# A change to a kernel

A Trainium2 kernel in raw Bass. Each change is traced through the code before it is run; then its result is given, and at the end why.

## The inputs

From the reference program:

~~~python
D_MODEL = 1024
BATCH = 1
SEQ = 512
DEPTH = 2
D_MIX = D_MODEL
POOL_WINDOWS = (2, 4, 8, 16)
POOL_GROUPS = len(POOL_WINDOWS)
POOL_WIDTH = D_MIX // 4
POOL_CH = POOL_WIDTH // POOL_GROUPS
SG_HEADS = 4
SG_WIDTH = D_MIX // 4
SG_DIM = SG_WIDTH // SG_HEADS
SG_CHUNK = 128
MLA_HEADS = 8
MLA_WIDTH = D_MIX - POOL_WIDTH - SG_WIDTH
V_DIM = MLA_WIDTH // MLA_HEADS
QK_NOPE = 64
QK_ROPE = 32
Q_LORA = D_MODEL // 4
KV_LORA = D_MODEL // 8
ROPE_THETA = 10000.0
Q_BLOCK = 128
ATTN_SCALE = (QK_NOPE + QK_ROPE) ** -0.5
IN_SPLITS = (POOL_WIDTH,
             POOL_WIDTH + SG_WIDTH,
             POOL_WIDTH + 2 * SG_WIDTH,
             POOL_WIDTH + 2 * SG_WIDTH + Q_LORA,
             POOL_WIDTH + 2 * SG_WIDTH + Q_LORA + KV_LORA)
N_IN = POOL_WIDTH + 2 * SG_WIDTH + Q_LORA + KV_LORA + QK_ROPE
N_EXPERTS = 64
TOP_K = 8
N_EXPERT_GROUPS = 8
TOPK_GROUPS = 4
EXPERT_FF = D_MODEL // 4
SHARED_FF = EXPERT_FF
ROUTED_SCALE = 2.5
EXPERT_BLOCK = 128
EPS = 1e-6
~~~

The reference program's inputs, by name, type and shape:

~~~text
x: float32 [1, 512, 1024]
c: float32 [1, 1024]
positions: int32 [1, 512]
w_ada: float32 [2, 1024, 6144]
b_ada: float32 [2, 6144]
w_in: float32 [2, 1024, 1184]
w_pool: float32 [2, 4, 64, 64]
pool_scale: float32 [2, 256]
w_spatial: float32 [2, 4, 128, 128]
b_spatial: float32 [2, 4, 128]
g_q: float32 [2, 256]
w_uq: float32 [2, 256, 768]
g_kv: float32 [2, 128]
w_ukv: float32 [2, 128, 1024]
w_out: float32 [2, 1024, 1024]
w_router: float32 [2, 1024, 64]
router_bias: float32 [2, 64]
w_gate: float32 [2, 64, 1024, 256]
w_up: float32 [2, 64, 1024, 256]
w_down: float32 [2, 64, 256, 1024]
ws_gate: float32 [2, 1024, 256]
ws_up: float32 [2, 1024, 256]
ws_down: float32 [2, 256, 1024]
final_gain: float32 [1024]
~~~

## The kernel

This version passes the check below. Parts that the changes do not touch are left out, as marked.

~~~python
from contextlib import ExitStack
import numpy as np
import concourse.bass as bass
from concourse import mybir
ALU = mybir.AluOpType
ACT = mybir.ActivationFunctionType
AX = mybir.AxisListType.X
F32 = mybir.dt.float32
F32R = mybir.dt.float32r
BF16 = mybir.dt.bfloat16
I32 = mybir.dt.int32
U32 = mybir.dt.uint32
P = 128
D = 1024
DC = D // P
T = 512
TJ = T // P
# ... lines 18 to 27 left out
E, TOPK, NG, PER_G, TOPG = 64, 8, 8, 8, 4
FF = 256
# ... lines 30 to 44 left out
def lay_constants():
# ... lines 46 to 55 left out
    put("ident", np.eye(P))
# ... lines 57 to 61 left out
    for g, w in enumerate(WINDOWS):
# ... lines 63 to 106 left out
def trunk(nc, ins, out, scratch):
# ... lines 108 to 110 left out
    with stack:
# ... lines 112 to 115 left out
        def sem(name):
            return stack.enter_context(nc.semaphore(name))
# ... lines 118 to 125 left out
        ident, ones = cst("ident"), cst("ones")
# ... lines 127 to 131 left out
        hT, hT_r = sb_both(stack, "hT", [P, DC, T])
# ... lines 133 to 138 left out
        bank = [stack.enter_context(nc.psum_tensor(f"bank{i}", [P, 512], F32)) for i in range(8)]
# ... lines 140 to 164 left out
        with start_block as block:
            @block.sync
            def _(sp):
                sp.dma_start(hT[:, 0, :].bitcast(I32), positions.to_broadcast([P, T])).then_inc(s_start, 16)
# ... lines 169 to 177 left out
            def _(dve):
# ... lines 179 to 184 left out
                link(dve.tensor_copy(identb[:], ident))
                link(dve.tensor_copy(causalb[:], cst("causal")))
                ang, turns, red = hT[:, 1, :], hT[:, 2, :], hT[:, 3, :]
                link(dve.tensor_copy(red, hT[:, 0, :].bitcast(I32)))
# ... lines 189 to 252 left out
def mixer(nc, ins, l, v):
    const, cst, x, mod, cos, sin, h, hT, mixT, stat, bank, dram = (
        v[k] for k in "const cst x mod cos sin h hT mixT stat bank dram".split())
    ident, ones, identb, causalb = v["ident"], v["ones"], v["identb"], v["causalb"]
# ... lines 257 to 259 left out
    with ExitStack() as stack:
        def sb(name, shape, dt=F32):
            return stack.enter_context(nc.sbuf_tensor(name, shape, dt))
# ... lines 263 to 293 left out
        v_att = hT[:, 0:4, :].rearrange("p j (h d) -> p j h d", h=HEADS)
        probs = h[:].rearrange("p a (b n) -> p (a b) n", b=2)
        probsT = hT[:, 4:8, :]
# ... lines 297 to 331 left out
        with nc.Block() as block:
            @block.sync
            def _(sp):
# ... lines 335 to 343 left out
                for g, cols in enumerate((slice(COL_CQ, NIN), slice(0, COL_CQ))):
# ... lines 345 to 368 left out
            def _(pool):
# ... lines 370 to 375 left out
                for n, c in enumerate(CHUNKS):
# ... lines 377 to 391 left out
            def _(act):
# ... lines 393 to 428 left out
                for j in range(TJ):
                    act.wait_ge(s_vatt, j + 1)
                    act.activation(hT[:, j, :], bank[4 + j % 2][:], ACT.Copy).then_inc(s_vatte, 1)
# ... lines 432 to 497 left out
            def _(dve):
# ... lines 499 to 527 left out
                def turned_lo(j):
                    dve.wait_ge(s_hT_hi, j + 1)
                    for b in range(2):
                        i = dve.tensor_tensor(hT_r[:, 4 * b:4 * b + 4, j * P:j * P + P], bank[2 * j + b][:].rearrange("p (c t) -> p c t", c=4),
                                              hT_hi[b][:, :, j * P:j * P + P].bitcast(F32), ALU.subtract)
                    i.then_inc(s_hT, 1)
                for j in range(TJ):
                    normed(j)
                for j in range(TJ):
                    turned_lo(j)
                for n, c in enumerate(CHUNKS):
# ... lines 539 to 632 left out
            def _(pe):
# ... lines 634 to 637 left out
                for j in range(TJ):
                    pe.wait_ge(s_h, j + 1)
                    for c in range(DC):
                        i = pe.transpose(bank[2 * j + c // 4][:, (c % 4) * P:(c % 4) * P + P], h[:, j % 2, c:D:DC], ident)
                    i.then_inc(s_hTps, 1)
                def product(to, left, right, passes=((0, 0), (1, 0), (0, 1))):
                    for n, c in enumerate(CHUNKS):
# ... lines 645 to 666 left out
                for b, col in enumerate((COL_CQ, COL_CQ + P, COL_CKV)):
# ... lines 668 to 670 left out
                for b, col in enumerate((COL_CQ, COL_CQ + P, COL_CKV)):
# ... lines 672 to 687 left out
                for hd in range(SGH):
                    i = pe.transpose(bank[7][:, hd * P:hd * P + P], w_sp[:, hd, :], ident)
# ... lines 690 to 719 left out
                for m in range(2):
                    pe.wait_ge(s_biased, m + 1)
                    for j in range(TJ):
                        i = pe.transpose(bank[m][:, j * P:j * P + P], gated[:, j, 2 * m:2 * m + 2, :].rearrange("p h d -> p (h d)"), ident)
# ... lines 724 to 748 left out
                def turn(n):
# ... lines 750 to 752 left out
                    for k in range(i + 1):
                        ins_ = pe.transpose(bank[5][:, k * P:k * P + P], probs[:, n % 4, k * P:k * P + P], ident)
# ... lines 755 to 798 left out
def experts(nc, ins, l, v):
    cst, x, mod, h, hT, mixT, stat, bank, dram = (v[k] for k in "cst x mod h hT mixT stat bank dram".split())
    ident, ones, cum_pairs = v["ident"], v["ones"], v["cum_pairs"]
    h2_dram, y_dram, gathered_dma, scattered_dma = v["h2_dram"], v["y_dram"], v["gathered_dma"], v["scattered_dma"]
    SHIFT2, SCALE2, GATE2 = 3, 4, 5
    with ExitStack() as stack:
        def sb(name, shape, dt=F32):
            return stack.enter_context(nc.sbuf_tensor(name, shape, dt))
# ... lines 807 to 810 left out
        raw_gu = [sb(f"raw_gu{i}", [P, 2, DC, FF]) for i in range(2)]
        raw_d = [sb(f"raw_d{i}", [P, 2, D]) for i in range(2)] + [x[:, 0:2, :]]
        pair_gu = [hT[:].rearrange("p a n -> p (a n)").rearrange("p (k c f) -> p k c f", k=2, c=DC),
# ... lines 814 to 824 left out
        with ExitStack() as early:
            def sbe(name, shape):
                return early.enter_context(nc.sbuf_tensor(name, shape, F32))
            ws_g, ws_u, ws_d = sbe("ws_g", [P, DC, FF]), sbe("ws_u", [P, DC, FF]), sbe("ws_d", [P, 2, D])
# ... lines 829 to 835 left out
            act_sT, act_s, sil_s = sbe("act_sT", [P, 2, P]), sbe("act_s", [P, TJ, FF]), sbe("sil_s", [P, FF])
        both_hi = [v["sb_both"](stack, f"w_hi{n}", [P, 4, 2, FF]) for n in "ab"]
        hi_d, hi_d_r = v["sb_both"](stack, "w_hid", [P, 2, D])
        w_hi = [t for _, t in both_hi] + [hi_d_r]
        both_lo = [v["sb_both"](stack, f"w_lo{n}", [P, 4, 2, FF]) for n in "ab"]
# ... lines 841 to 849 left out
        act_b, sil_b = mod[:, SCALE2, 512:512 + FF], mod[:, SCALE2, 512 + FF:1024]
# ... lines 851 to 854 left out
        s_logit, s_score, s_M, s_MT, s_MTe, s_ranks, s_ranked = (sem(n) for n in "s_logit s_score s_M s_MT s_MTe s_ranks s_ranked".split())
        s_count, s_nb, s_cum, s_cume, s_tab, s_table = (sem(n) for n in "s_count s_nb s_cum s_cume s_tab s_table".split())
        s_sgu, s_ssil, s_sact, s_sT, s_sTe, s_sdown, s_sx = (sem(n) for n in "s_sgu s_ssil s_sact s_sT s_sTe s_sdown s_sx".split())
        y_part = [plain[:].rearrange("p c g f -> p (c g f)").rearrange("p (k n) -> p k n", k=2) for plain, _ in both_hi + both_lo]
        room = [raw_gu[0][:].rearrange("p g c f -> p (g c f)"), raw_gu[1][:].rearrange("p g c f -> p (g c f)"), hT[:].rearrange("p a n -> p (a n)")]
# ... lines 860 to 884 left out
        def begin():
            return group_steps(0, 0, 0, 0, 0, ((0, 0), (0, 1)))
# ... lines 887 to 905 left out
        def steps(eng, step):
            more, spare, group = spares(eng)
            def go(todo, then, prev, closed):
                known = todo + then + [None, None]
                for i, s in enumerate(todo):
                    step(s, known[i - 1] if i else prev, known[i + 1], known[i + 2], closed and i == len(todo) - 1)
            go(begin(), spare(0), None, True)
# ... lines 913 to 924 left out
        with nc.Block() as block:
            @block.sync
            def _(sp):
                sp.dma_start(w_router[:], dram("w_router", l).rearrange("o (p c) e -> p (o c) e", c=DC)).then_inc(s_w, 16)
                sp.dma_start(bias[:], dram("router_bias", l).to_broadcast([P, E])).then_inc(s_w, 16)
                sp.dma_start(ws_g[:], dram("ws_gate", l).rearrange("o (p c) f -> p (o c) f", c=DC)).then_inc(d_ws, 16)
                sp.dma_start(ws_u[:], dram("ws_up", l).rearrange("o (p c) f -> p (o c) f", c=DC)).then_inc(d_ws, 16)
                sp.dma_start(ws_d[:], dram("ws_down", l).rearrange("o (p c) n -> p (o c) n", c=2)).then_inc(d_ws, 16)
                def leading(s, k):
                    at = (bass.ds(l, 1), slice(s.side, s.side + 1))
                    if k == 0:
                        for i, w in enumerate((wg, wu)):
# ... lines 937 to 939 left out
                one, two, both = begin()
# ... lines 941 to 947 left out
                def load_one(s, k, sooner=0):
                    at = (bass.ds(l, 1), bass.ds(expert_of(sp, s.col), 1))
                    if k == 0:
                        wait(sp, lo[1], s.order - 1)
                        for i, w in enumerate((wg, wu)):
                            sp.dma_start(raw_gu[s.side][:, i], w[at].rearrange("a b (p c) f -> p (a b c) f", c=DC)).then_inc(raw_gu_in[s.side], 16)
                    else:
                        wait(sp, lo[2], s.order - sooner)
                        if s.down_at == 1:
                            sp.wait_ge(s_down, begin()[2].n + 1)
# ... lines 958 to 960 left out
                def load_two(s, last, i, k):
                    at = (bass.ds(l, 1), bass.ds(expert_of(sp, s.col + i), 1))
                    if k == 0:
                        if last is None and i == 0:
                            sp.wait_ge(s_sgu, TJ)
# ... lines 966 to 969 left out
                        for j, w in enumerate((wg, wu)):
# ... lines 971 to 1039 left out
            def _(pool):
# ... lines 1041 to 1070 left out
                    pool.wait_ge(s_sidx, s.n + 1)
                    pool.wait_ge(s_yout, s.n + 1)
                    pool.nop().then_inc(s_started, 1)
                    by_rows(s, lambda rows: pool.indirect_dma_start(
                        out=y_dram, in_=yb[s.par][0:rows], in_offset=None,
                        out_offset=bass.IndirectOffsetOnAxis(ap=sidx[s.par][0:rows, 0:1].bitcast(U32), axis=0),
                        bounds_check=bound_y, oob_is_err=False).then_inc(scattered_dma[s.par], 16))
                def scattered(half, par):
                    pool.wait_ge(scattered_dma[par], (before + half) * 16)
                    pool.nop().then_inc(s_scattered, 1)
                gather(begin()[0])
                gather(begin()[1])
                gathered(begin()[0])
                def step(s, prev, next_, after, closed):
                    if next_ is not None:
                        gathered(next_)
                    if after is not None:
                        gather(after)
                    if isinstance(s.n, int) and s.n < 2:
                        pool.nop().then_inc(s_scattered, 1)
                    else:
                        scattered(s.half, s.par)
                    if prev is not None:
                        scatter(prev)
                    if closed:
                        scatter(s)
                end = steps(pool, step)
                scattered(end, 0)
                scattered(end, 1)
                pool.reg_add(cum_pairs, cum_pairs, pool.to_reg(end))
            @block.scalar
            def _(act):
                for j in range(TJ):
                    act.wait_ge(s_hTps, j + 1)
                    for b in range(2):
                        i = act.activation(hT[:, 4 * b:4 * b + 4, j * P:j * P + P],
                                           bank[2 * (j % 2) + b][:].rearrange("p (c t) -> p c t", c=4), ACT.Copy)
# ... lines 1108 to 1117 stand in the diff
                    act.activation(act_sT[:], bank[5][:, 0:2 * P].rearrange("p (c t) -> p c t", c=2), ACT.Copy).then_inc(s_sTe, 1)
                def part_hi(k, s):
                    if k < 2:
                        act.wait_ge(raw_gu_in[s.side], (s.order - s.side) * 16 + 32)
                        act.activation(w_hi[k][:].rearrange("p c g f -> p g c f"), raw_gu[s.side][:, :, 4 * k:4 * k + 4, :], ACT.Copy).then_inc(hi[k], 1)
                    else:
                        act.wait_ge(raw_d_in[s.down_at], s.down_load * 16 + 16)
                        act.activation(w_hi[2][:], raw_d[s.down_at][:], ACT.Copy).then_inc(hi[2], 1)
                def turned(s):
                    act.wait_ge(s_turn, s.n + 1)
                    wait(act, s_gu, s.n)
                    for b in range(2):
                        i = act.activation((hbT_hi if s.kind == "one" else hbT)[:, 4 * b:4 * b + 4, :],
                                           bank_t[b][:].rearrange("p (c t) -> p c t", c=4), ACT.Copy)
                    i.then_inc(s_hb_hi, 1)
                def y_out(s):
                    act.wait_ge(s_down, s.n + 1)
                    act.wait_ge(s_scattered, s.n + 1)
# ... lines 1136 to 1148 stand in the diff
                    if alone:
                        part_hi(2, s)
                    if split:
                        if s.kind == "one":
                            act.wait_ge(s_gu_half, s.order + 1)
                            part_hi(0, next_)
                    if s.kind == "one" and prev is None and not closed:
                        act.wait_ge(s_gu_half, s.order + 1)
                        part_hi(2, s)
                    act.wait_ge(s_gu, s.n + 1)
                    wait(act, s_act, s.n)
                    act.activation(sil_b, bank_g[s.par][:, 0:FF], ACT.Silu).then_inc(s_sil, 1)
                    if split and s.kind == "one":
                        part_hi(1, next_)
                    if split and s.kind == "two":
                        part_hi(0, next_)
                    if next_ is not None and not alone:
                        turned(next_)
                    if split and s.kind == "two":
                        part_hi(1, next_)
                    if prev is not None:
                        y_out(prev)
                    for one in downs(s, prev, next_, closed):
                        part_hi(2, one)
                    act.wait_ge(s_actT, s.n + 1)
                    act.activation((actT_hi if s.kind == "one" else actT)[:], bank_a[:, 0:2 * P].rearrange("p (c t) -> p c t", c=2), ACT.Copy).then_inc(s_aT_hi, 1)
                    if alone:
                        turned(next_)
                    if closed:
                        y_out(s)
                steps(act, step)
                with act.If(l < DEPTH - 1):
                    v["first_out"](act, s_first).then_inc(s_moved, 1)
                    act.wait_ge(s_moved, 1)
                for j in range(TJ):
                    act.wait_ge(s_xout, j + 1)
# ... lines 1185 to 1188 left out
            def _(dve):
# ... lines 1190 to 1198 left out
                def shared_act(j):
                    dve.wait_ge(s_ssil, j + 1)
                    dve.tensor_tensor(act_s[:, j, :], bank[j % 2][:, FF:2 * FF], sil_s[:], ALU.mult).then_inc(s_sact, 1)
                def shared_sum(j):
                    for b in range(2):
                        dve.wait_ge(s_sdown, 2 * j + b + 1)
                        link(dve.tensor_tensor(shared_y[:, b, :], bank_s[b][:], mod[:, GATE2, 512 * b:512 * b + 512], ALU.mult))
                        dve.tensor_tensor(x[:, j, 512 * b:512 * b + 512], x[:, j, 512 * b:512 * b + 512], shared_y[:, b, :], ALU.add).then_inc(s_sx, 1)
                score, sel_score, junk, chosen, weight, left = (rt[:, k] for k in range(6))
# ... lines 1208 to 1210 left out
                dve.wait_ge(s_score, 1)
                dve.wait_ge(s_w, 32)
                link(dve.tensor_tensor(sel_score, score, bias[:].unsqueeze(1).to_broadcast([P, TJ, E]), ALU.add))
                for j in range(TJ):
                    for g in range(NG):
                        i = dve.max(top[:, j * NG + g, :], sel_score[:, j, g * PER_G:g * PER_G + PER_G])
                link(i)
                group = small[:, 0:TJ * NG].rearrange("p (j g) -> p j g", j=TJ)
                link(dve.tensor_tensor(small[:, 0:TJ * NG], top[:, :, 0], top[:, :, 1], ALU.add))
                better, ties = junk, left
                this = group.unsqueeze(3).to_broadcast(grouped)
                for j in range(TJ):
                    this, other = group[:, j, :].unsqueeze(2).to_broadcast([P, NG, NG]), group[:, j, :].unsqueeze(1).to_broadcast([P, NG, NG])
                    dve.tensor_tensor(by_group(better)[:, j], other, this, ALU.is_gt)
                    i = dve.tensor_tensor(by_group(ties)[:, j], other, this, ALU.is_equal)
                link(i)
                link(dve.tensor_tensor(ties, ties, cst("lower_group").unsqueeze(1).to_broadcast([P, TJ, E]), ALU.mult))
                link(dve.tensor_tensor(better, better, ties, ALU.add))
                keep = small[:, 32:64].rearrange("p (j g) -> p j g", j=TJ)
                link(dve.tensor_reduce(small[:, 32:64], better.rearrange("p j (g e) -> p (j g) e", g=NG), AX, ALU.add))
                link(dve.tensor_scalar(small[:, 32:64], small[:, 32:64], float(TOPG), None, ALU.is_lt))
                link(dve.tensor_scalar(small[:, 0:32], small[:, 32:64], -MASKED, MASKED, ALU.mult, ALU.add))
                def spread(a):
                    return a.rearrange("p (q o) -> p q o", o=1).to_broadcast([P, TJ * NG, PER_G])
                flat = [a.rearrange("p j (g e) -> p (j g) e", g=NG) for a in (sel_score, left)]
                link(dve.tensor_tensor(flat[0], flat[0], spread(small[:, 32:64]), ALU.mult))
                link(dve.tensor_tensor(flat[0], flat[0], spread(small[:, 0:32]), ALU.add))
                for j in range(TJ):
                    link(dve.max(top[:, j, :], sel_score[:, j, :]))
                    i = dve.match_replace(out=left[:, j, :], in_to_replace=top[:, j, :], in_values=sel_score[:, j, :], imm_value=TAKEN)
                link(i)
                dve.tensor_scalar(chosen, left, (TAKEN + MASKED) / 2, None, ALU.is_lt).then_inc(s_M, 1)
                dve.wait_ge(s_M, 1)
                link(dve.tensor_tensor(weight, score, chosen, ALU.mult))
                link(dve.tensor_reduce(small[:, 0:TJ], weight, AX, ALU.add))
                link(dve.reciprocal(small[:, 4:8], small[:, 0:TJ]))
# ... lines 1247 to 1253 stand in the diff
                dve.tensor_scalar(key, n_, float(E), cst("tie", E), ALU.mult, ALU.add)
                link(dve.scalar_tensor_tensor(out=cnt[0:E, 1, 0:E], in0=bank[5][0:E, 320:320 + E], scalar=float(E), in1=cst("ties", E), op0=ALU.mult, op1=ALU.add))
                link(dve.tensor_scalar(cnt[0:E, 2, 0:E], cnt[0:E, 1, 0:E], key, None, ALU.is_gt))
                link(dve.tensor_reduce(pos, cnt[0:E, 2, 0:E], AX, ALU.add))
                link(dve.tensor_scalar(wide, pos, float(E // 2), float(LANE), ALU.is_lt, ALU.mult))
                link(dve.scalar_tensor_tensor(out=over, in0=n_, scalar=-float(LANE), in1=wide, op0=ALU.add, op1=ALU.subtract))
                link(dve.tensor_scalar(small[0:E, 8:12], cst("steps", E), over, None, ALU.is_lt))
                dve.tensor_reduce(small[0:E, 12:13], small[0:E, 8:12], AX, ALU.add).then_inc(s_nb, 1)
                dve.tensor_scalar(cnt[0:E, 1, 0:NTAB], cst("place", E), pos, None, ALU.is_equal)
                dve.wait_ge(s_nb, 1)
                dve.wait_ge(s_MT, 1)
                dve.tensor_copy(chosenT[0:E], bank[7][0:E, :].rearrange("p (j t) -> p j t", j=TJ)).then_inc(s_MTe, 1)
                dve.wait_ge(s_cum, 1)
                link(dve.tensor_copy(small[0:E, 13:14], bank[5][0:E, 257:258]))
                link(dve.tensor_tensor(small[0:E, 15:16], small[0:E, 13:14], small[0:E, 12:13], ALU.subtract))
                dve.tensor_scalar(cnt[0:E, 2, 0:2 * MORE], cst("spare", E), small[0:E, 15:16], None, ALU.is_ge)
                dve.tensor_scalar(cnt[0:E, 2, 2 * MORE:4 * MORE], cst("spare", E), small[0:E, 13:14], None, ALU.is_ge)
                link(dve.scalar_tensor_tensor(out=small[0:E, 20:21], in0=small[0:E, 15:16], scalar=-float(P), in1=wide, op0=ALU.mult, op1=ALU.add))
                dve.tensor_scalar(cnt[0:E, 0, :], ones[0:E, :], small[0:E, 20:21], LANE - NOWHERE, ALU.mult, ALU.add)
                dve.tensor_tensor(cnt[0:E, 1, 4:FIRST], cnt[0:E, 2, 0:2 * MORE], cnt[0:E, 2, 2 * MORE:4 * MORE], ALU.subtract).then_inc(s_cume, 1)
                dve.wait_ge(s_ranks, 1)
                for j in range(TJ):
                    link(dve.tensor_tensor(junk[:, j, :], bank[6][:, j * E:j * E + E], chosen[:, j, :], ALU.mult))
                link(dve.tensor_scalar(left, chosen, -NO_SLOT, NO_SLOT, ALU.mult, ALU.add))
                link(dve.tensor_tensor(rank[:].rearrange("p e j -> p j e"), junk, left, ALU.add))
                dve.wait_ge(s_tab, 1)
                dve.tensor_copy(block_expert[:], bank[7][0:1, 0:NTAB])
                dve.memset(rank_off[:, FIRST:NTAB], 0.0)
                link(dve.tensor_tensor(rank_off[:, 4:FIRST], cst("spare_rank"), bank[7][:, 2 * P:2 * P + 2 * MORE], ALU.add))
                link(dve.tensor_tensor(cnt[0:1, 2, 0:NTAB], bank[7][0:1, P:P + NTAB], cst("lane_rows", 1), ALU.add))
                link(dve.tensor_tensor(cnt[0:1, 2, 4:FIRST], cnt[0:1, 2, 4:FIRST], rank_off[0:1, 4:FIRST], ALU.subtract))
                dve.tensor_scalar(block_rows[:], cnt[0:1, 2, 0:NTAB], 0.0, float(T), ALU.max, ALU.min)
                link(dve.tensor_copy(small[0:1, 21:22], bank[7][0:1, 3 * P:3 * P + 1]))
                link(dve.tensor_scalar(cnt[0:1, 0, 0:MORE], cst("even", 1), small[0:1, 21:22], None, ALU.is_lt))
                link(dve.tensor_reduce(small[0:1, 22:23], cnt[0:1, 0, 0:MORE], AX, ALU.add))
                dve.tensor_copy(more_pairs[:, 0:1], small[0:1, 22:23])
                link(dve.tensor_scalar(more_pairs[:, 1:2], small[0:1, 22:23], -2.0, float(FIRST), ALU.mult, ALU.add))
                dve.wait_ge(s_ranks, 2)
                for j in range(TJ):
                    dve.tensor_scalar(meta[:, j, :, 1], bank[4][:, j * E:j * E + E], float(T), cst("token")[:, j:j + 1], ALU.mult, ALU.add)
                    i = dve.tensor_scalar(meta[:, j, :, 0], chosen[:, j, :], 0.0, cst("token")[:, j:j + 1], ALU.mult, ALU.add)
                i.then_inc(s_table, 1)
                def select(s):
                    of = [expert_of(dve, s.col + k) for k in range(1 if s.kind == "one" else 2)]
                    wait(dve, s_list, s.n)
                    def match(e, at, by):
                        to, n = sel[:, :, at], at.stop - at.start
                        slots = cst("slots")[:, 0:n].unsqueeze(1).to_broadcast([P, TJ, n])
                        ranks = rank[:, bass.ds(e, 1), :].rearrange("p e j -> p (e j)").unsqueeze(2).to_broadcast([P, TJ, n])
                        if by is None:
                            return dve.tensor_tensor(to, slots, ranks, ALU.is_equal)
                        return dve.scalar_tensor_tensor(out=to, in0=slots, scalar=by, in1=ranks, op0=ALU.add, op1=ALU.is_equal)
                    if s.kind == "one":
                        match(of[0], slice(0, P), rank_off[:, bass.ds(s.col, 1)] if s.spare else None).then_inc(s_sel, 1)
                    else:
                        match(of[0], slice(0, LANE), None)
                        match(of[1], slice(LANE, P), None).then_inc(s_sel, 1)
                def listing(s):
                    dve.wait_ge(s_list, s.n + 1)
                    wait(dve, s_gathered, s.n - 1)
                    for at, k in ((slice(0, P), 0),) if s.kind == "one" else ((slice(0, LANE), 0), (slice(LANE, P), 3)):
                        dve.tensor_copy(listed[at, bass.ds(s.col, 1), :].rearrange("p b k -> p (b k)"), bank_l[at, k:k + 3])
                        i = dve.tensor_scalar(gidx[s.par][at], bank_l[at, k:k + 1], NO_SLOT, None, ALU.add)
                    i.then_inc(s_gidx, 1)
                def part_lo(k, s):
                    dve.wait_ge(hi[k], s.order + 1)
                    if k < 2:
                        dve.tensor_tensor(w_lo[k][:].rearrange("p c g f -> p g c f"), raw_gu[s.side][:, :, 4 * k:4 * k + 4, :],
                                          w_hi[k][:].bitcast(F32).rearrange("p c g f -> p g c f"), ALU.subtract).then_inc(lo[k], 1)
                    else:
                        dve.tensor_tensor(w_lo[2][:], raw_d[s.down_at][:], w_hi[2][:].bitcast(F32), ALU.subtract).then_inc(lo[2], 1)
                def turned_lo(s):
                    dve.wait_ge(s_hb_hi, s.n + 1)
                    for b in range(2):
                        i = dve.tensor_tensor(hbT_lo[:, 4 * b:4 * b + 4, :], bank_t[b][:].rearrange("p (c t) -> p c t", c=4),
# ... lines 1329 to 1345 stand in the diff
                    if after is not None:
                        select(after)
                    if alone:
                        part_lo(2, s)
                    if split and s.kind == "one":
                        part_lo(0, next_)
                    if s.kind == "one" and prev is None and not closed:
                        part_lo(2, s)
                    if after is not None:
                        listing(after)
                    dve.wait_ge(s_sil, s.n + 1)
                    wait(dve, s_actT, s.n)
                    dve.wait_ge(s_gidx, s.n + 1)
                    dve.scalar_tensor_tensor(out=act_b, in0=bank_g[s.par][:, FF:2 * FF], scalar=listed[:, bass.ds(s.col, 1), 2],
                                             in1=sil_b, op0=ALU.mult, op1=ALU.mult).then_inc(s_act, 1)
                    def act_lo():
                        dve.wait_ge(s_aT_hi, s.n + 1)
                        dve.tensor_tensor(actT_lo[:], bank_a[:, 0:2 * P].rearrange("p (c t) -> p c t", c=2), actT_hi[:].bitcast(F32), ALU.subtract).then_inc(s_aT_lo, 1)
                    if alone:
                        act_lo()
                    if split:
                        if s.kind == "two":
                            part_lo(0, next_)
                        turned_lo(next_)
                        part_lo(1, next_)
                    for one in downs(s, prev, next_, closed):
                        part_lo(2, one)
                    if s.kind == "one" and not alone:
                        act_lo()
                    dve.wait_ge(s_scattered, s.n + 1)
                    dve.tensor_scalar(sidx[s.par][:], listed[:, bass.ds(s.col, 1), 1], NO_SLOT, None, ALU.add).then_inc(s_sidx, 1)
                steps(dve, step)
                dve.wait_ge(d_x_back, 16)
                for j in range(TJ):
                    for k in range(4):
                        part = y_part[k]
                        dve.wait_ge(y_in[k], 16 * (j + 1))
                        if k == 0:
                            dve.tensor_tensor(yb[0], part[:, 0], part[:, 1], ALU.add).then_inc(s_ysum, 1)
                        else:
                            link(dve.tensor_tensor(yb[0], yb[0], part[:, 0], ALU.add))
                            dve.tensor_tensor(yb[0], yb[0], part[:, 1], ALU.add).then_inc(s_ysum, 1)
                        dve.wait_ge(s_ysum, 4 * j + k + 1)
                    link(dve.tensor_tensor(yb[0], yb[0], mod[:, GATE2, :], ALU.mult))
                    dve.tensor_tensor(x[:, j, :], x[:, j, :], yb[0], ALU.add).then_inc(s_xout, 1)
                    dve.wait_ge(s_xout, j + 1)
            @block.tensor
            def _(pe):
                def turn_tokens(j):
                    pe.wait_ge(s_h, j + 1)
                    wait(pe, s_hT, j - 1)
                    for c in range(DC):
                        i = pe.transpose(bank[2 * (j % 2) + c // 4][:, (c % 4) * P:(c % 4) * P + P], h2[j][:, c:D:DC], ident)
                    i.then_inc(s_hTps, 1)
                def logits(j):
                    pe.wait_ge(s_hT, j + 1)
                    for c in range(DC):
                        i = pe.matmul(bank[4][:, j * E:j * E + E], hT[:, c, j * P:j * P + P], w_router[:, c, :], start=c == 0, stop=c == DC - 1)
                    return i
                turn_tokens(0)
                pe.wait_ge(s_w, 32)
                for j in range(1, TJ):
# ... lines 1408 to 1419 stand in the diff
                    for c in range(2):
                        i = pe.transpose(bank[5][:, c * P:c * P + P], act_s[:, j, c:FF:2], ident)
                    i.then_inc(s_sT, 1)
                    pe.wait_ge(s_sTe, j + 1)
                    for b in range(2):
                        wait(pe, s_sx, 2 * (j - 1) + b + 1)
                        for c in range(2):
                            i = pe.matmul(bank_s[b][:], act_sT[:, c, :], ws_d[:, c, 512 * b:512 * b + 512], start=c == 0, stop=c == 1)
# ... lines 1428 to 1434 stand in the diff
                    pe.matmul(bank[5][0:E, 256:257], chosen[:, j, :], ones[:, 0:1], start=j == 0, stop=j == TJ - 1)
# ... lines 1436 to 1451 stand in the diff
                    i = pe.matmul(bank[4][:, j * E:j * E + E], chosenT[0:E, j, :], cst("before", E)[:, 0:E], start=True, stop=True)
                i.then_inc(s_ranks, 1)
                pe.wait_ge(s_cume, 1)
                pe.matmul(bank[7][0:1, 0:NTAB], cst("which", E), cnt[0:E, 1, 0:NTAB], start=True, stop=True)
# ... lines 1456 to 1462 stand in the diff
                    wait(pe, s_gidx, s.n)
                    for k, e in enumerate(experts_):
                        for j in range(TJ):
                            i = pe.matmul(bank_l[:, 3 * k:3 * k + 3], sel[:, j, :], meta[:, j, bass.ds(e, 1), :].rearrange("p e k -> p (e k)"), start=j == 0, stop=j == TJ - 1)
                    i.then_inc(s_list, 1)
                def turn(s):
                    pe.wait_ge(s_gathered, s.n + 1)
                    for c in range(DC):
                        i = pe.transpose(bank_t[c // 4][:, (c % 4) * P:(c % 4) * P + P], hb[s.par][:, c:D:DC], ident)
                    i.then_inc(s_turn, 1)
                def product(dst, a_hi, a_lo, b_hi, b_lo, first, last):
                    pe.matmul(dst, a_hi, b_hi, start=first, stop=False)
                    pe.matmul(dst, a_hi, b_lo, start=False, stop=False)
                    return pe.matmul(dst, a_lo, b_hi, start=False, stop=last)
                lanes = slice(0, LANE), slice(LANE, P)
                def gate_up(s):
                    wait(pe, s_act, s.n - 1)
                    if s.kind == "one":
                        pe.wait_ge(s_hb_lo, s.order + 1)
                        for k in range(2):
                            pe.wait_ge(lo[k], s.order + 1)
                            for c in range(4):
                                cc = 4 * k + c
                                i = product(bank_g[s.par][:], hbT_hi[:, cc, :], hbT_lo[:, cc, :],
                                            w_hi[k][:, c].rearrange("p g f -> p (g f)"), w_lo[k][:, c].rearrange("p g f -> p (g f)"), cc == 0, cc == DC - 1)
                            i.then_inc((s_gu_half, s_gu)[k], 1)
                    else:
                        pe.wait_ge(s_hb_hi, s.n + 1)
                        for k in range(2):
                            pe.wait_ge(pair_gu_in[k], s.order * 32 + 32)
                        for c in range(DC):
                            for k, lane in enumerate(lanes):
                                i = pe.matmul(bank_g[s.par][lane, :], hbT[:, c, lane], pair_gu[k][:, :, c, :], start=c == 0, stop=c == DC - 1)
                        i.then_inc(s_gu, 1)
                def down(s):
                    wait(pe, s_yout, s.n)
                    if s.kind == "one":
                        pe.wait_ge(s_aT_lo, s.order + 1)
                        pe.wait_ge(lo[2], s.order + 1)
                        for c in range(2):
                            for b in range(2):
                                w = slice(512 * b, 512 * b + 512)
                                i = product(bank_y[b][:], actT_hi[:, c, :], actT_lo[:, c, :], w_hi[2][:, c, w], w_lo[2][:, c, w], c == 0, c == 1)
                    else:
                        pe.wait_ge(s_aT_hi, s.n + 1)
                        for k in range(2):
                            pe.wait_ge(pair_d_in[k], s.order * 16 + 16)
                        for b in range(2):
                            for c in range(2):
                                for k, lane in enumerate(lanes):
                                    i = pe.matmul(bank_y[b][lane, :], actT[:, c, lane], pair_d[k][:, c, 512 * b:512 * b + 512], start=c == 0, stop=c == 1)
                    i.then_inc(s_down, 1)
                def turn_act(s):
                    pe.wait_ge(s_act, s.n + 1)
                    pe.wait_ge(s_sx, 2 * TJ)
                    for c in range(2):
                        i = pe.transpose(bank_a[:, c * P:c * P + P], act_b[:, c:FF:2], ident)
# ... lines 1520 to 1531 stand in the diff
                        list_block(after)
                    if next_ is not None:
                        turn(next_)
                    if prev is not None:
                        down(prev)
                    turn_act(s)
                    if closed:
                        down(s)
                steps(pe, step)
                with pe.If(l < DEPTH - 1):
                    pe.wait_ge(d_coming_row, 16)
                    v["first_pieces"](pe, coming, coming_row, d_coming, s_first)
        clear(nc, sems)
_NAMES = ["x", "c", "positions", "w_ada", "b_ada", "w_in", "w_pool", "pool_scale", "w_spatial", "b_spatial", "g_q", "w_uq",
          "g_kv", "w_ukv", "w_out", "w_router", "router_bias", "w_gate", "w_up", "w_down", "ws_gate", "ws_up", "ws_down",
          "final_gain"]
def kernel(**inputs):
    import concourse.bacc as bacc
    from concourse.bass_utils import run_bass_kernel_spmd
    arrays = {n: np.ascontiguousarray(inputs[n]) for n in _NAMES}
    arrays["const"] = lay_constants()
    nc = bacc.Bacc("TRN2", target_bir_lowering=False, num_devices=1)
    ins = {n: nc.dram_tensor(f"in_{n}", a.shape, mybir.dt.from_np(a.dtype), kind="ExternalInput").ap() for n, a in arrays.items()}
    out = nc.dram_tensor("out_0", (1, T, D), F32, kind="ExternalOutput").ap()
    h2_rows = nc.dram_tensor("h2_rows", (T, D), F32, kind="Internal").ap()
    y_rows = nc.dram_tensor("y_rows", (TOPK * T, D), F32, kind="Internal").ap()
    x_rows = nc.dram_tensor("x_rows", (2 * P, D), F32, kind="Internal").ap()
    trunk(nc, ins, out, (h2_rows, y_rows, x_rows))
    r = run_bass_kernel_spmd(nc, [{f"in_{n}": a for n, a in arrays.items()}], core_ids=[0])
    return r.results[0]["out_0"]
~~~

## The check

Each version is built for the chip and then run in the instruction-level simulator with its race detector on. The run must end, and the outputs must be finite and agree with the reference within bounds. A version can fail by a data race, a semaphore race, a deadlock, NaN or inf, wrong values, a read of memory that it has not written, or a refusal by the build. The simulator fills memory that was never written with NaN and refuses most reads of bytes that still belong to an earlier tile.

## Change 1, to the kernel above

~~~diff
--- before.py
+++ after.py
@@ -1108,10 +1108,12 @@
                     i.then_inc(s_hT, 1)
                 act.wait_ge(s_logit, 1)
                 act.activation(rt[:, 0], bank[4][:, 0:TJ * E].rearrange("p (j e) -> p j e", j=TJ), ACT.Sigmoid).then_inc(s_score, 1)
-                for j in range(TJ):
+                def shared_silu(j):
                     act.wait_ge(s_sgu, j + 1)
                     wait(act, s_sact, j)
                     act.activation(sil_s[:], bank[j % 2][:, 0:FF], ACT.Silu).then_inc(s_ssil, 1)
+                shared_silu(0)
+                shared_silu(1)
                 def shared_turned(j):
                     act.wait_ge(s_sT, j + 1)
                     wait(act, s_sdown, 2 * j)
@@ -1136,13 +1138,13 @@
                     for b in range(2):
                         i = act.activation(yb[s.par][:, 512 * b:512 * b + 512], bank_y[b][:], ACT.Copy)
                     i.then_inc(s_yout, 1)
-                shared_turned(0)
-                shared_turned(1)
                 part_hi(0, begin()[0])
+                shared_silu(2)
                 part_hi(1, begin()[0])
+                shared_silu(3)
                 turned(begin()[0])
-                shared_turned(2)
-                shared_turned(3)
+                for j in range(TJ):
+                    shared_turned(j)
                 def step(s, prev, next_, after, closed):
                     split = next_ is not None and next_.kind == "one"
                     alone = s.kind == "one" and closed
@@ -1247,7 +1249,6 @@
                 link(dve.tensor_scalar(small[:, 4:8], small[:, 4:8], 2.5, None, ALU.mult))
                 dve.tensor_tensor(meta[:, :, :, 2], weight, small[:, 4:8].unsqueeze(2).to_broadcast([P, TJ, E]), ALU.mult)
                 shared_act(0)
-                shared_act(1)
                 dve.wait_ge(s_count, 1)
                 n_, key, pos, wide, over = (small[0:E, i:i + 1] for i in (14, 16, 17, 18, 19))
                 link(dve.tensor_copy(n_, bank[5][0:E, 256:257]))
@@ -1329,17 +1330,18 @@
                                               hbT_hi[:, 4 * b:4 * b + 4, :].bitcast(F32), ALU.subtract)
                     i.then_inc(s_hb_lo, 1)
                 dve.wait_ge(s_h2, 16 * TJ)
-                for n in range(2):
-                    select(begin()[n])
-                    shared_act(2 + n)
-                    listing(begin()[n])
-                shared_sum(0)
+                select(begin()[0])
+                shared_act(1)
+                listing(begin()[0])
+                select(begin()[1])
+                listing(begin()[1])
                 part_lo(0, begin()[0])
-                shared_sum(1)
+                shared_act(2)
                 part_lo(1, begin()[0])
+                shared_act(3)
                 turned_lo(begin()[0])
-                shared_sum(2)
-                shared_sum(3)
+                for j in range(TJ):
+                    shared_sum(j)
                 def step(s, prev, next_, after, closed):
                     split = next_ is not None and next_.kind == "one"
                     alone = s.kind == "one" and closed
@@ -1408,12 +1410,14 @@
                     turn_tokens(j)
                     logits(j - 1)
                 logits(TJ - 1).then_inc(s_logit, 1)
+                def shared_half(j, k):
+                    for c in range(DC):
+                        i = pe.matmul(bank[j % 2][:, k * FF:k * FF + FF], hT[:, c, j * P:j * P + P], (ws_g, ws_u)[k][:, c, :], start=c == 0, stop=c == DC - 1)
+                    return i
                 def shared(j):
                     wait(pe, s_sact, j - 1)
-                    for k, w in enumerate((ws_g, ws_u)):
-                        for c in range(DC):
-                            i = pe.matmul(bank[j % 2][:, k * FF:k * FF + FF], hT[:, c, j * P:j * P + P], w[:, c, :], start=c == 0, stop=c == DC - 1)
-                    i.then_inc(s_sgu, 1)
+                    shared_half(j, 0)
+                    shared_half(j, 1).then_inc(s_sgu, 1)
                 def shared_down(j):
                     pe.wait_ge(s_sact, j + 1)
                     wait(pe, s_sTe, j)
@@ -1428,7 +1432,7 @@
                         i.then_inc(s_sdown, 1)
                 pe.wait_ge(d_ws, 48)
                 shared(0)
-                shared(1)
+                shared_half(1, 0)
                 chosen = rt[:, 3]
                 pe.wait_ge(s_M, 1)
                 for j in range(TJ):
@@ -1436,16 +1440,15 @@
                 for j in range(TJ):
                     i = pe.matmul(bank[5][0:E, 320:320 + E], ones[:, 0:E], chosen[:, j, :], start=j == 0, stop=j == TJ - 1)
                 i.then_inc(s_count, 1)
+                for j in range(TJ):
+                    i = pe.transpose(bank[7][0:E, j * P:j * P + P], chosen[:, j, :], ident)
+                i.then_inc(s_MT, 1)
                 for j in range(TJ):
                     for k in range(j + 1):
                         i = pe.matmul(bank[6][:, j * E:j * E + E], cst("before") if k == j else ones, chosen[:, k, :], start=k == 0, stop=k == j)
                 i.then_inc(s_ranks, 1)
-                for j in range(TJ):
-                    i = pe.transpose(bank[7][0:E, j * P:j * P + P], chosen[:, j, :], ident)
-                i.then_inc(s_MT, 1)
                 pe.wait_ge(s_nb, 1)
                 pe.matmul(bank[5][0:E, 257:258], cst("upto", E)[:, 0:E], small[0:E, 12:13], start=True, stop=True).then_inc(s_cum, 1)
-                shared(2)
                 pe.wait_ge(s_MTe, 1)
                 pe.wait_ge(s_score, 1)
                 for j in range(TJ):
@@ -1456,7 +1459,7 @@
                 pe.matmul(bank[7][0:1, P:P + NTAB], small[0:E, 14:15], cnt[0:E, 1, 0:NTAB], start=True, stop=True)
                 pe.matmul(bank[7][:, 2 * P:2 * P + 2 * MORE], cnt[0:E, 0, :], cnt[0:E, 1, 4:FIRST], start=True, stop=True)
                 pe.matmul(bank[7][0:1, 3 * P:3 * P + 1], small[0:E, 12:13], ones[0:E, 0:1], start=True, stop=True).then_inc(s_tab, 1)
-                shared(3)
+                shared_half(1, 1).then_inc(s_sgu, 1)
                 def list_block(s):
                     experts_ = [expert_of(pe, s.col + k) for k in range(1 if s.kind == "one" else 2)]
                     pe.wait_ge(s_sel, s.n + 1)
@@ -1520,12 +1523,12 @@
                     i.then_inc(s_actT, 1)
                 pe.wait_ge(s_table, 1)
                 list_block(begin()[0])
-                shared_down(0)
                 list_block(begin()[1])
-                shared_down(1)
+                shared(2)
+                shared(3)
                 turn(begin()[0])
-                shared_down(2)
-                shared_down(3)
+                for j in range(TJ):
+                    shared_down(j)
                 def step(s, prev, next_, after, closed):
                     gate_up(s)
                     if after is not None:
~~~

### Trace

1. Hunks in order.
 - ACT 1: the `sil_s` loop over `bank[0]`/`bank[1]` becomes `shared_silu(j)`. Only j=0 and 1 run there.
 - ACT 2: `part_hi(0)`, `shared_silu(2)`, `part_hi(1)`, `shared_silu(3)`, `turned`, then four `shared_turned`. Touches `w_hi[0..1]`, `hi`, `s_ssil`, `act_sT`, `bank[5]`.
 - DVE 1: `shared_act(1)` leaves the routing section.
 - DVE 2: `shared_act(1)` sits between `select` and `listing` of step 0. `shared_act(2)` and `(3)` are interleaved with `part_lo`, and the sums come last.
 - PE 1: `shared_half(j, k)` writes columns `k*FF:k*FF+FF` of `bank[j%2]`, reading `hT` and `ws_g` or `ws_u`.
 - PE 2: `shared_half(1, 0)` is issued alone, without an increment.
 - PE 3: the `bank[7]` transposes (`s_MT`) precede the `bank[6]` ranks (`s_ranks`), and `shared(2)` is removed.
 - PE 4: `shared_half(1, 1)` takes `shared(3)`'s place.
 - PE 5: two `list_block`, then `shared(2)`, `shared(3)`, `turn`, then four `shared_down`.

2. ACT 1, semaphore values. `s_sgu` becomes 1 at `shared(0)`, 2 at `shared_half(1, 1).then_inc(s_sgu, 1)`, 3 and 4 at `shared(2)` and `shared(3)`. `shared_silu(1)` waits for `s_sgu` 2 and `s_sact` 1. The latter comes from `shared_act(0)`, which needs only `s_ssil` 1. DVE's routing section no longer asks for `s_ssil` 2, so PE can reach `shared_half(1, 1)`. No cycle here.

3. PE 1 and PE 2, accumulation bits. Does the late start of `shared_half(1, 1)` damage columns 0:256 of `bank[1]`? Its first matmul clears written-bits over the bank. By the Trainium skill's PSUM page, only bits are cleared, not data. The half-0 group ended with `stop=c == DC - 1` at c=7 and never accumulates again, so its sums stay. ACT reads them only after `s_sgu` 2. Closed.

4. PE 3. Does exchanging ranks and transposes starve DVE? DVE waits `s_count`, increments `s_nb`, then waits `s_MT`. PE issues `s_count`, `s_MT`, `s_ranks` 1, and only then waits `s_nb`. DVE's `chosenT` copy reads bank 7 while PE writes bank 6, and `s_MTe` follows. The removed `shared(2)` carried only its own `s_sact` wait. Closed.

5. PE 4 and PE 5, waits.
 - `list_block(0)` needs `s_sel` 1 from `select(begin()[0])`, issued before `shared_act(1)`.
 - `shared_act(1)` needs `s_ssil` 2, hence `s_sgu` 2, already issued by PE.
 - `listing(0)` gives `s_gidx` 1, which `list_block(1)` wants. `select(1)` gives `s_sel` 2.
 - `shared(2)` waits `s_sact` 1 and `shared(3)` waits `s_sact` 2. Both are available.
 - `shared_silu(2)` waits `s_sgu` 3 and `s_sact` 2; `shared_silu(3)` waits 4 and 3. `shared_act(2)` comes after `part_lo(0)`, which needs `hi[0]` 1 from `part_hi(0)`, issued earlier on ACT.
 - `turn` depends on the gather, whose index comes from the listings.
 The waits among these lines complete.

6. The last four trips. `shared_down(0)` transposes into `bank[5]`, `shared_turned(0)` gives `s_sTe` 1, two matmul groups give `s_sdown` 1 and 2, and `shared_sum(0)` gives `s_sx` 1 and 2. Trip 3 waits `s_sTe` 3, writes `act_sT` after `s_sdown` 6, and writes `bank_s[b]` after `s_sx` 5+b. `turn_act` waits `s_sx` 8. The definitions of `bank_s`, `bank_t` and `bank_l` are left out.

7. ACT 2, the move of `part_hi`. Who else uses the bytes of `w_hi[0]`? The allocations are:
 `with ExitStack() as early:`
 `ws_g, ws_u, ws_d = sbe("ws_g", [P, DC, FF]), sbe("ws_u", [P, DC, FF]), sbe("ws_d", [P, 2, D])`
 The block ends after `act_sT`, `act_s`, `sil_s`, and at the outer indentation stands
 `both_hi = [v["sb_both"](stack, f"w_hi{n}", [P, 4, 2, FF]) for n in "ab"]`.
 The early tensors are released there, yet PE still reads them in the block below. Sizes per partition: `ws_g` 8·256·4 = 8192 bytes, `ws_u` 8192, `ws_d` 2·1024·4 = 8192. `w_hi[0]` is 4·2·256·4 = 8192, `w_hi[1]` 8192, `hi_d` 8192. With the first released bytes handed out first, `w_hi[0]` lies on `ws_g`, `w_hi[1]` on `ws_u` and `hi_d` on `ws_d`. The body of `sb_both` is left out, but an early release followed by same-sized tensors has no other evident purpose.

8. How did the version before the change keep these apart? ACT ran `shared_turned(0)`, `shared_turned(1)`, then `part_hi(0)`. `shared_turned(1)` waits `s_sT` 2, incremented inside `shared_down(1)`. PE issued `shared(3)` before `shared_down(1)`, and the Trainium skill's TensorE page says MATMULs complete in program order. So every read of `ws_g` and `ws_u` was finished before `w_hi[0]` was written. `hi_d` is also written late: `part_hi(2, ...)` occurs only inside `step`, after `shared_turned(3)`.

9. What holds `part_hi(0)` back now? Before it ACT has passed `shared_silu(1)`, so `s_sgu` is at least 2. Its own wait is
 `act.wait_ge(raw_gu_in[s.side], (s.order - s.side) * 16 + 32)`, a load into the separate `raw_gu`. Some lines of that load are left out, but the printed start of `leading` for k=0 goes directly to `for i, w in enumerate((wg, wu))`. Then it writes `w_hi[0]`.
 Meanwhile PE has still to run `shared(2)` and `shared(3)`: 2·8 matmuls reading `ws_g[:, c, :]` and 16 reading `ws_u[:, c, :]`. PE reaches them only after `s_table`, `s_sel` 1, `s_gidx` 1 and `s_sel` 2, a long stretch of DVE work. None of those waits orders PE's reads before ACT's write. `shared_silu(2)`, which waits `s_sgu` 3, stands after `part_hi(0)`.

10. `part_hi(1)` follows `shared_silu(2)`, so `s_sgu` is 3 and `shared(2)` is done. `shared(3)` needs `s_sgu` 4, waited for on ACT only by `shared_silu(3)`, one line later. Its reads of `ws_u` are thus unordered against the write of `w_hi[1]`. With the assumed placement, both halves lose their protection.

11. `part_lo(0)` and `part_lo(1)` write `w_lo`, which comes after `hi_d`, over the early tensors of the left-out lines, possibly as far as `act_sT`, `act_s` or `sil_s`. Before the change `part_lo(0)` already ran while `shared_down(2)` was still to read `act_s[:, 2]`, which points to `act_s` lying beyond it. The exact offsets are not printed, so nothing more is drawn from this.

12. Could `hT` be overwritten too early? `load_two` for the first pair has `sp.wait_ge(s_sgu, TJ)`, so 4 still means that all shared products are done. Closed.

13. Weighing. The semaphore chains complete and the split bank is sound. The reuse of `ws_g` and `ws_u` by `w_hi` has lost its only ordering, the path through `s_sT` 2. ACT's write and PE's later reads have no semaphore between them. Wrong shared-expert values would follow too, but the detector should meet the unordered access first. The remaining doubt is the unseen placement in `sb_both` and the left-out load lines. The forecast is a data race on SBUF between `part_hi(0)` and `shared(2)`/`shared(3)`.

Verdict before the run: it fails with a data race (chance of passing: 12 in 100).

### Result

The version read memory that it had not written, or went out of bounds.

~~~text
RuntimeError: Attempt to read data for sbuf tensor ws_g (id: 64) accessed memory that's potentially conflicting with
  - w_hia_r (line 113, 
~~~

## Trying a fix

Step 9 of the trace found this fault. The refused read is of `ws_g` (id 64); line 113 belongs to `w_hia_r`, the view that `part_hi(0)` fills, and the message is cut there. A wait for `s_sgu` at `TJ` covers step 10's `ws_u` too.

~~~diff
--- before.py
+++ after.py
@@ -1139,4 +1139,5 @@
                         i = act.activation(yb[s.par][:, 512 * b:512 * b + 512], bank_y[b][:], ACT.Copy)
                     i.then_inc(s_yout, 1)
+                act.wait_ge(s_sgu, TJ)
                 part_hi(0, begin()[0])
                 shared_silu(2)
~~~

`s_sgu` reaches 4 only after the last reads of `ws_g` and `ws_u`, so both `part_hi` writes follow them. PE needs only `s_sact` 2 for `shared(3)`, which `shared_silu(1)` and `shared_act(1)` supply earlier, so no cycle appears. The remaining risk is another overlap of early tensors, such as `sil_s` or `act_s` under `w_lo`, or a left-out wait in the load lines. The old order makes such an overlap unlikely. Chance of passing: 79 in 100.

The patched version passed the check.

The patched version passed, though it was not run on a chip. The wait cures the fault and gives up the overlap of `part_hi(0)` with `shared(2)` and `shared(3)`. It also holds back `shared_silu(2)`, which itself needs only `s_sgu` 3. The order for `w_hi[1]` was not tested alone. The forecast says "PE needs only `s_sact` 2 for `shared(3)`"; PE must also pass `s_table`, `s_sel` 2 and `s_gidx` 1. DVE supplies these before `part_lo(0)`. The forecast's overlaps under `w_lo` were guesses at left-out lines. Its "The old order makes such an overlap unlikely" does not hold for `sil_s`: in the old order its last read, in `shared_act(3)`, stood before `part_lo(0)` on DVE with the `link` waits of `shared_sum(0)` between them, so that order could not have shown the overlap.

## Why change 1 failed

The deciding rule is the one that the check's message shows: it refuses a read of bytes that another tile has taken over, here a read of `ws_g` in bytes of `w_hia_r`. Before the change, `shared_turned(0)` stood before `part_hi(0)` on ACT and waited for `s_sT` 1, which PE gives after `shared(3)`. By the Trainium skill's TensorE page MATMULs complete in program order, so no shared product was still reading.

A chip could be harmed: the bytes are shared and no semaphore orders the read, so PE could multiply by expert weights (not run).

The trace in hindsight. Steps 7 to 9 reached the real pair; step 13 chose the wrong report: "the detector should meet the unordered access first". It assumed without checking that race detection precedes the ownership check. The check's own text says that the simulator "refuses most reads of bytes that still belong to an earlier tile", and step 9 had shown that ACT could write early while PE waits through "a long stretch of DVE work". That likely schedule points to the refusal.

Step 8 credits `s_sT` 2, and step 13 calls that path the only ordering. PE issued `shared(3)` before `shared_down(0)` too, so the `s_sT` 1 wait in `shared_turned(0)` already protected `w_hi[0]` in the passing kernel.

The second pair, step 10's `w_hi[1]` over `ws_u`, rests on likely placement that the message does not name. The patched version orders it as well, since `s_sgu` at `TJ` is waited for before `part_hi(0)`, and `part_hi(1)` comes later on ACT.

To carry over. When a change moves a write to a buffer that reuses the bytes of a closed allocation stack, find the last read of the old tensor and the wait that puts it before the write. If the write can run first, expect this check to be able to refuse the old tensor's read as another tile's data rather than to report a race.
